# A change to a kernel

A Trainium2 kernel in raw Bass. Each change is traced through the code before it is run; then its result is given, and at the end why.

## The inputs

From the reference program:

~~~python
D_MODEL = 1024
BATCH = 1
SEQ = 256
DEPTH = 1
CHUNK = 64
Q_BLOCK = 128
MEM_LEN = 256
EPS = 1e-6
MLA_HEADS = 4
MLA_Q_RANK = 256
MLA_KV_RANK = 128
MLA_NOPE = 64
MLA_ROPE = 32
MLA_V = 128
ROPE_THETA = 10000.0
FOX_HEADS = 4
FOX_DIM = 64
CHK_HEADS = 4
CHK_DIM = 64
CHK_LEFT = 8
BAND = (CHK_LEFT + 1) * CHUNK
REL_MAX = 128
REL_SIZE = (CHUNK - 1) + REL_MAX + 1
A_WIDTH = MLA_HEADS * MLA_V
B_WIDTH = FOX_HEADS * FOX_DIM
C_WIDTH = CHK_HEADS * CHK_DIM
MIX_WIDTH = A_WIDTH + B_WIDTH + C_WIDTH
IN_SIZES = (MLA_Q_RANK, MLA_KV_RANK, MLA_ROPE,
            B_WIDTH, B_WIDTH, B_WIDTH, FOX_HEADS,
            C_WIDTH, C_WIDTH, C_WIDTH)
IN_WIDTH = sum(IN_SIZES)
IN_SPLIT_POINTS = tuple(int(v) for v in np.cumsum(IN_SIZES)[:-1])
CROSS_HEADS = 4
CROSS_DIM = 128
CROSS_WIDTH = CROSS_HEADS * CROSS_DIM
FFN_HIDDEN = ((-(-(8 * D_MODEL) // 3) + 255) // 256) * 256
DEPTH_2 = 2
N_EVEN = (DEPTH_2 + 1) // 2
N_ODD = DEPTH_2 // 2
GM_GROUPS = 4
GM_CH = D_MODEL // 8
def setup_inputs(seed=0):
    out = dict(first_inputs(seed))
    for name, value in second_inputs(seed + 1).items():
        if name != "x":
            out[name + "_2"] = value
    return out
def setup_inputs(seed=0):
    import zlib
    import numpy as np
    out = dict(_drawn_inputs(seed))
    spreads = {}
    factors = {'norm_cross': 8.0,
     'norm_mem': 6.01,
     'norm_mix_2': 5.898,
     'norm_ffn_2': 38.6,
     'ev_g_v_2': 41.723,
     'ev_b_s_2': 30.842,
     'ev_pool_scale_2': 22.169,
     'od_lam_q1_2': 64.0,
     'od_lam_k1_2': 64.0,
     'od_lam_q2_2': 131.375,
     'od_lam_k2_2': 7.397,
     'od_g_sub_2': 200.0,
     'final_norm_2': 22.5,
     'norm_ffn': 5.046}
    for name, (base, spread) in spreads.items():
        noise = np.random.default_rng([zlib.crc32(name.encode()), seed]).standard_normal(out[name].shape)
        drawn = base * np.exp(spread * noise) if base else spread * noise
        out[name] = jnp.asarray(drawn.astype(out[name].dtype))
    for name, factor in factors.items():
        out[name] = (out[name] * factor).astype(out[name].dtype)
    return out
~~~

## The kernel

This version passes the check below. Parts that the changes do not touch are left out, as marked.

~~~python
from contextlib import ExitStack
import numpy as np
import concourse.bass as bass
from concourse import mybir
P = 128
D = 1024
KT = D // P
T = 256
NB = T // P
EPS = 1e-6
NEG = -1e30
MLA_H, NOPE, ROPE, MLA_V = 4, 64, 32, 128
QK = NOPE + ROPE
FFN = 2816
FT = FFN // P
HEADS8, TOPK, NKEYS = 8, 16, 128
SETS = 2 * HEADS8
TILES = NKEYS
SUB = 2.0 ** -40
SUB_MAX = 2.0 ** 26
SUM_MAX = 3.4028234663852886e38 * SUB * SUB
LAM_INIT = 0.8 - 0.6 * float(np.exp(-0.3))
WINDOWS = (2, 4, 8, 16)
F32 = mybir.dt.float32
I32 = mybir.dt.int32
U32 = mybir.dt.uint32
F32R = mybir.dt.float32r
ALU = mybir.AluOpType
ACT = mybir.ActivationFunctionType
AX = mybir.AxisListType.X
SLOTS = 3
SLOT = 4096
E_SLOTS = 3
STEP = 6
CANDS = 16 + 7 * 8 + 8
# ... lines 36 to 43 stand in the diff
FILLERS = {("y", 0): 11, ("cross", 1): 8, ("ffn", 1): 8, ("mix_0", 0): 18, ("peer_0", 1): 10, ("sub", 0): 18, ("peer_1", 1): 10,
           "mix_1": 20, ("gu", 0): 6, ("probs", 0): 6, ("probs", 6): 6, ("probs", 8): 9, ("values", 4): 5, ("values", 6): 5, ("values", 15): 5}
COLS = {}
_at = 0
for _name, _n in (("norm_mix", 8), ("q_norm", 2), ("kv_norm", 1), ("out_norm", 8), ("norm_cross", 8),
                  ("norm_mem", 8), ("norm_ffn", 8), ("final_norm", 8), ("ada_b", 96),
                  ("norm_mix_2", 16), ("norm_ffn_2", 16), ("g_v", 4), ("pool_scale", 4), ("b_s", 4),
                  ("g_sub", 1), ("final_norm_2", 8), ("f_bias", 4)):
    COLS[_name] = (_at, _n)
    _at += _n
NCOLS = _at
def _plan():
    order = [("win", i) for i in range(5)] + [("mla",), ("ck",), ("cv",), ("wo", 0), ("wo", 1), ("wcq",), ("wco",)]
    order += [("gu", i) for i in range(FT // 2)] + [("down", i) for i in range(6)]
    order += [("ev", 0), ("ev", 1), ("ev", 2), ("evs",), ("evo", 0), ("evo", 1)] + [("pq", 0, i) for i in range(4)]
    order += [("od", i) for i in range(6)] + [("odo", 0), ("odo", 1)] + [("pq", 1, i) for i in range(4)]
    return order
STREAM = _plan()
WIN = (0, 416, 928, 1188, 1700, 1956)
IN_PARTS = [("gu", i) for i in range(FT // 2)] + [("down", i) for i in range(6)] + [("od", i) for i in range(1, 6)]
ADA_BLOCKS = 96
BLOCKS_BEHIND = {("wcq",): 3, ("gu", 0): 6, ("gu", 1): 5, ("ev", 0): 3, ("ev", 1): 3, ("pool",): 11, ("evs",): 9, ("evo", 1): 14}
BLOCKS_BEHIND |= {name: 3 for name in [("gu", i) for i in range(3, 11)] + [("down", i) for i in range(6)]}
BLOCKS_A = 59
BUFFER = [b % 3 if b < BLOCKS_A else (b - BLOCKS_A) % 7 for b in range(ADA_BLOCKS)]
assert sum(BLOCKS_BEHIND.values()) == ADA_BLOCKS
SIZE = {("mla",): 2 * 384 + 768, ("evs",): 1024, ("down", 5): 2048}
SIZE |= {("win", i): KT * (WIN[i + 1] - WIN[i]) for i in range(5)}
def gate_steps(g):
    every = range(GATE_TILES * KT * g // (T // GROUP), GATE_TILES * KT * (g + 1) // (T // GROUP))
# ... lines 74 to 77 left out
def program(nc, d, out):
    ctx = ExitStack()
    with ctx:
# ... lines 81 to 83 left out
        def sem(name):
            if name not in sems:
                sems[name] = ctx.enter_context(nc.semaphore(name))
            return sems[name]
        shared = (("HN", NB * D), ("HT", KT * T), ("ring", SLOTS * SLOT),
                  ("arena", T * NKEYS))
        with ExitStack() as whole_floats:
            hn_flat, ht_flat, ring, arena = [whole_floats.enter_context(nc.sbuf_tensor(name, [P, n], F32))[:, :] for name, n in shared]
# ... lines 92 to 98 left out
        HT = ht_flat.rearrange("p (k t) -> p k t", k=KT)
# ... lines 100 to 123 left out
        def r3(a, n):
            return a.rearrange("p (a b) -> p a b", a=n)
        w_high = r3(parts_r[:, 0:2 * SLOT], 2)
        ht_parts = [r3(parts_r[:, i * KT * T:(i + 1) * KT * T], KT) for i in (4, 5)]
# ... lines 128 to 222 left out
        pq_high = [r3(a, KT) for a in (act_parts_r[:, 0:KT * 256], hn_r, parts_r[:, ch.at - parts_at:ch.at - parts_at + KT * 256])]
        assert CHOICE_TILES * T >= KT * 256 and parts_at < ch.at <= parts_at + 3 * SLOT - KT * 256
        ht_c = [r3(behind_r[:, i * KT * T:(i + 1) * KT * T], KT) for i in range(2)]
# ... lines 226 to 243 left out
        def norm(src, dst, segs, junk=None):
            return dict(src=src, dst=dst, segs=segs, junk=junk or dst)
        whole = [(0, D)]
        NORMS = {
            "mix": norm(lambda b: X[:, b, :], lambda b: HN[:, b, :], whole),
            "mem": norm(lambda b: mem[:, b, :], lambda b: mem[:, b, :], whole,
                        lambda b: mem_t.rearrange("p k t -> p (k t)")[:, b * D:(b + 1) * D]),
            "lat": norm(lambda b: pa[:, b, 0:384], lambda b: lat_n[:, b, :], [(0, 256), (256, 384)]),
            "y": norm(lambda b: ymix[:, b, :], lambda b: HN[:, b, :], [(0, 512), (512, 768), (768, 1024)]),
            "cross": norm(lambda b: X[:, b, :], lambda b: HN[:, b, :], whole),
            "ffn": norm(lambda b: X[:, b, :], lambda b: HN[:, b, :], whole),
            "end1": norm(lambda b: X[:, b, :], lambda b: HN[:, b, :], whole),
            "mix_0": norm(lambda b: X[:, b, :], lambda b: HN[:, b, :], whole),
            "peer_0": norm(lambda b: X[:, b, :], lambda b: HN[:, b, :], whole),
            "mix_1": norm(lambda b: X[:, b, :], lambda b: HN[:, b, :], whole),
            "sub": norm(lambda b: do[:, b, :], lambda b: HN[:, b, :], [(128 * h, 128 * h + 128) for h in range(8)]),
            "peer_1": norm(lambda b: X[:, b, :], lambda b: HN[:, b, :], whole),
            "end2": norm(lambda b: X[:, b, :], lambda b: HN[:, b, :], whole),
# ... lines 262 to 277 left out
        def unit_of(kind, b, g=0):
# ... lines 279 to 284 left out
            elif kind == "fox":
                u["qk"] = []
                for h in PAIRED:
                    q = slice(64 * (h % 2), 64 * (h % 2) + 64)
# ... lines 289 to 296 left out
            elif kind == "chk":
                u["qk"] = []
                for h in PAIRED:
                    q = slice(64 * (h % 2), 64 * (h % 2) + 64)
# ... lines 301 to 309 left out
            else:
                u["qk"] = []
                for i in range(4):
                    h, q = 2 * g + i % 2, slice(64 * (i // 2), 64 * (i // 2) + 64)
# ... lines 314 to 331 left out
        def weights(name):
            s = chunk_no[name] % SLOTS
            return ring[:, s * SLOT:s * SLOT + SIZE.get(name, SLOT)]
# ... lines 335 to 350 left out
        def wait_drained(eng, name):
            i = tile_no[name]
            eng.wait_ge(sem(f"drained{i % 8}"), i // 8 + 1)
# ... lines 354 to 377 left out
        def _(pe):
# ... lines 379 to 394 left out
            def turned_in_parts(name, ht_ready=None):
                w = parts(name)
                for i in range(2):
# ... lines 398 to 400 left out
                    for j in range(2):
                        for k in range(KT):
                            if ht_ready is not None and i == j == k % 2 == 0:
                                pe.wait_ge(sem("ht_parts"), ht_ready + k // 2 + 1)
                            c = slice(i * 256 + j * P, i * 256 + (j + 1) * P)
                            mm = in_parts(t[:, j * T:(j + 1) * T], [p[:, k, c] for p in w], [h[:, k, :] for h in ht_parts], k == 0, k == KT - 1)
                    released[name] = publish(mm, (name, i))
            def rows_in_parts(name):
                pe.wait_ge(sem("ht_parts"), 8)
                w = parts(name)
                for b in range(NB):
                    t = claim((name, b))
                    for k in range(KT):
                        mm = in_parts(t, [h[:, k, b * P:(b + 1) * P] for h in ht_parts], [p[:, k, :] for p in w], k == 0, k == KT - 1)
                    released[name] = publish(mm, (name, b))
            def rows(chunk, name, src, w, n, nk=KT, norm=None, ready=None):
                for b in range(NB):
                    t = claim((name, b))
                    for k in range(nk):
                        if norm is not None and k % 4 == 0:
                            wait_drained(pe, (norm, b, k))
# ... lines 422 to 426 left out
            def turned(chunk, name, src, w, n, norm=None):
                for i in range(n // 256):
                    t = claim((name, i))
                    for j in range(2):
                        for k in range(KT):
                            if norm is not None and i == j == k % 4 == 0:
                                for b in range(NB):
                                    wait_drained(pe, (norm, b, k))
                            mm = pe.matmul(t[:, j * T:(j + 1) * T], w[:, k, i * 256 + j * P:i * 256 + (j + 1) * P],
                                           src[:, k, :], start=(k == 0), stop=(k == KT - 1))
                    released[chunk] = publish(mm, (name, i))
# ... lines 438 to 440 left out
            def turn(norm, nk=KT):
                n = NORMS[norm]
                for b in range(NB):
                    for i in range(0, nk, 4):
                        t = claim((norm, b, i))
                        if i == 0:
                            fill(t, (norm, b))
                            pe.wait_ge(sem("normed"), NB * n["no"] + b + 1)
                        for k in range(i, min(i + 4, nk)):
                            mm = pe.transpose(t[:, (k - i) * P:(k - i + 1) * P], n["dst"](b)[:, k * P:(k + 1) * P], ident)
                        publish(mm, (norm, b, i))
# ... lines 452 to 505 left out
            for i in range(5):
                wait_weights(pe, ("win", i))
                n = WIN[i + 1] - WIN[i]
                w = r3(weights(("win", i)), KT)
                (turned if i in (1, 3) else rows)(("win", i), ("win", i), HT, w, n, norm=None if i else "mix")
# ... lines 511 to 515 left out
            w = weights(("mla",))
            rows(("mla",), "mq", lat_t, r3(w[:, 0:768], 2), 384, 2, norm="lat")
# ... lines 518 to 524 left out
            turned(("ck",), "ck", mem_t, r3(weights(("ck",)), KT), 512, norm="mem")
# ... lines 526 to 529 left out
            rows(("cv",), "cv", mem_t, r3(weights(("cv",)), KT), 512)
# ... lines 531 to 536 left out
            for i in range(2):
                wait_weights(pe, ("wo", i))
                rows(("wo", i), ("wo", i), HT, r3(weights(("wo", i)), KT), 512, norm=None if i else "y")
            turn("cross")
            wait_weights(pe, ("wcq",))
            turned(("wcq",), "wcq", HT, r3(weights(("wcq",)), KT), 512, norm="cross")
# ... lines 543 to 548 left out
            w = r3(weights(("wco",)), 4)
# ... lines 550 to 558 left out
                turned_in_parts(("gu", i), ht_ready=0 if i == 0 else None)
            down = [claim(("down", b, half)) for b in range(NB) for half in range(2)]
            for c in range(6):
                if c == 5:
                    spread("end1", diag_f)
                name = ("down", c)
                nk = 4 if c < 5 else 2
                w = parts(name, nk)
                pe.wait_ge(sem("act_ready"), (4 * c + nk) // 2)
                for k in range(nk):
                    kt = 4 * c + k
                    for b in range(NB):
                        for half in range(2):
                            mm = in_parts(down[2 * b + half], [a[:, kt, b * P:(b + 1) * P] for a in (act_high, act_low)],
                                          [p[:, k, half * 512:(half + 1) * 512] for p in w], kt == 0, kt == FT - 1)
                            if kt == FT - 1:
                                released[name] = publish(mm, ("down", b, half))
                if c < 5:
                    mm.then_inc(sem("down_read"), 1)
                    released[name] = (sem("down_read"), c + 1)
            def experts(l):
                turn(f"peer_{l}")
                def key_scores(h):
                    pe.wait_ge(sem("stored"), STORED[f"pq_{l}_{h}"])
                    t = claim((f"sc_{l}", h))
                    for s in range(2):
                        for b in range(NB):
                            mm = pe.matmul(t[:, (2 * s + b) * P:(2 * s + b + 1) * P], pq_t[:, 2 * h + s, b * P:(b + 1) * P],
                                           keys_t[:, 2 * h + s, :], start=True, stop=True)
                    publish(mm, (f"sc_{l}", h))
# ... lines 589 to 608 stand in the diff
                        pe.wait_ge(sem("keys_loaded"), 16 * (l + 1))
                    if h != 1:
                        key_scores(max(h - 1, 0))
                key_scores(HEADS8 - 1)
                for bank in range(8):
                    pe.wait_ge(sem(f"drained{bank}"), (len(tile_no) - 1 - bank) // 8 + 1)
                def early_scores(n, steps):
                    if 0 in steps:
                        pe.wait_ge(sem(f"early_u{n % P_SLOTS}_arrived"), 16 * (l * len(range(n % P_SLOTS, EARLY, P_SLOTS)) + n // P_SLOTS + 1))
                        if n >= 2:
                            pe.wait_ge(sem("early_kept"), l * EARLY + n - 1)
                    for k in steps:
                        mm = pe.matmul(ps[:, 4 + n % 2, 0:T], pre_u[:, n % P_SLOTS, k * P:(k + 1) * P], HT[:, k, :],
                                       start=(k == 0), stop=(k == KT - 1))
                    if KT - 1 in steps:
                        mm.then_inc(sem("expert_scored"), 1)
                for n in range(AFTER_CHOICE):
                    early_scores(n, range(KT))
                pe.wait_ge(sem("early_kept"), l * EARLY + AFTER_CHOICE)
                pe.wait_ge(sem("chosen"), l + 1)
                for b in range(NB):
                    t = claim((f"slots_{l}", b))
                    for a in range(3):
                        mm = pe.transpose(t[:, a * P:(a + 1) * P], chosen[:, a, b, :], ident)
                    publish(mm, (f"slots_{l}", b))
                for bank in range(8):
                    pe.wait_ge(sem(f"drained{bank}"), (len(tile_no) - 1 - bank) // 8 + 1)
                for n in range(AFTER_CHOICE, CHOICE_TILES):
                    early_scores(n, range(KT))
                def gate_products(g):
# ... lines 639 to 654 left out
                def expert_scores(j, ready):
                    pe.wait_ge(sem("expert_u"), ready)
                    for k in range(KT):
                        c = slice(k * P, (k + 1) * P)
# ... lines 659 to 661 left out
                def expert_values(j, ready, first=False, last=False, low=None):
# ... lines 663 to 665 left out
                    for b in range(NB):
                        for half in range(2):
                            t, c = slice(b * P, (b + 1) * P), slice(half * 512, (half + 1) * 512)
# ... lines 669 to 694 left out
            turned(("ev", 0), ("ev", 0), HT, r3(weights(("ev", 0)), KT), 512, norm="mix_0")
            for i in (1, 2):
                wait_weights(pe, ("ev", i))
                rows(("ev", i), ("ev", i), HT, r3(weights(("ev", i)), KT), 512)
# ... lines 699 to 701 left out
            w = weights(("evs",))
# ... lines 703 to 729 left out
            for i in range(2):
                wait_weights(pe, ("evo", i))
                rows(("evo", i), ("evo", i), HT, r3(weights(("evo", i)), KT), 512, ready=None if i else even_ready)
# ... lines 733 to 737 left out
            rows(("od", 0), ("od", 0), HT, r3(weights(("od", 0)), KT), 512, norm="mix_1")
# ... lines 739 to 748 left out
            for i in range(2):
                wait_weights(pe, ("odo", i))
                rows(("odo", i), ("odo", i), HT, r3(weights(("odo", i)), KT), 512, norm=None if i else "sub")
# ... lines 752 to 758 left out
        def _(act):
            own = [0]
            def step(ins):
                own[0] += 1
                ins.then_inc(sem("act_steps"), 1)
            def settle():
                act.wait_ge(sem("act_steps"), own[0])
# ... lines 766 to 787 left out
            def gain_second(name, g, shift):
                for i in range(0, KT, 4):
                    t = wait_tile(act, (name, 1, i))
                    for k in range(i, i + 4):
                        ins = act.activation(HT[:, k, P:2 * P], t[:, (k - i) * P:(k - i + 1) * P], ACT.Identity,
# ... lines 793 to 796 left out
            def store(dst, name, func=ACT.Copy, src=None):
                t = wait_tile(act, name)
                ins = act.activation(dst, t if src is None else src(t), func)
# ... lines 800 to 806 left out
            def put(dst, name, func=ACT.Copy, src=None):
                store(dst, name, func, src)
                name_of_last[0] = name
            def high_part(name):
# ... lines 811 to 815 left out
                act.activation(weights_high(name), weights(name), ACT.Copy).then_inc(sem("weights_high"), 1)
# ... lines 817 to 869 left out
            for name, dst in (("mq_t", mq_t), ("mk_t", mk_t)):
                for b in range(NB):
                    put(dst[0:QK, :, b * P:(b + 1) * P], (name, b, 0), src=lambda t: r3(t[0:QK, :], 4))
# ... lines 873 to 914 left out
                if b:
                    act.wait_ge(sem("end_means"), 1)
                    act.activation(newton[:, 8:10], newton[:, 0:2], ACT.Sqrt).then_inc(sem("end_rooted"), 1)
                act.wait_ge(sem("x_rows"), b + 1)
                settle()
                act.activation(HN[:, b, :], x_rows[:, b, :], ACT.Square, accum_out=ss[:, mix + b:mix + b + 1]).then_inc(sem("end_squares"), 1)
            act.wait_ge(sem("end_means"), 2)
            act.activation(newton[:, 24:26], newton[:, 16:18], ACT.Sqrt).then_inc(sem("end_rooted"), 1)
            act.sem_inc(sem("rooted"), 2 * NB)
            sub = NORMS["sub"]
            def sub_squares(b):
                act.wait_ge(sem("y_ready"), 2 + b)
                for i, (lo, hi) in enumerate(sub["segs"]):
                    c = sub["col"] + 8 * b + i
                    step(act.activation(HN[:, b, lo:hi], do[:, b, lo:hi], ACT.Square, accum_out=ss[:, c:c + 1]))
            def sub_root(b):
                c = slice(sub["col"] + 8 * b, sub["col"] + 8 * b + 8)
                settle()
                act.activation(rms[:, c], ss[:, c], ACT.Sqrt, bias=vec[:, 58:59], scale=1.0 / P).then_inc(sem("rooted"), 1)
            def experts(l):
                root(f"peer_{l}", f"mix_{l}")
                gain_second(f"peer_{l}", gain_of(l, 4), mod(l, 3))
                def put_queries(h):
                    put(pq_t[:, 2 * h:2 * h + 2].rearrange("p a t -> p (a t)"), ((("pq", l, h // 2), h % 2), 0))
                    stored(f"pq_{l}_{h}")
                def put_scores(h):
                    put(sc[:, 2 * h:2 * h + 2].rearrange("p s b n -> p (s b n)"), (f"sc_{l}", h))
                    stored(f"sc_{l}_{h}")
                def query_weights_high(h):
# ... lines 944 to 959 stand in the diff
                    dst = early[:, n] if n < CHOICE_TILES else meanwhile[:, n - CHOICE_TILES]
                    act.activation(dst, ps[:, 4 + n % 2, 0:T], ACT.Gelu).then_inc(sem("early_kept"), 1)
                for n in range(AFTER_EXP):
                    keep_scores(n)
                act.wait_ge(sem("gate_in"), l + 1)
                act.activation(chosen_h[:, 2], fin_v.rearrange("p (h b) k -> p h b k", b=NB), ACT.Exp).then_inc(sem("gate_exp"), 1)
                for n in range(AFTER_EXP, CHOICE_TILES):
                    keep_scores(n)
                act.wait_ge(sem("slots"), 2 * l + 2)
                for g in range(NG):
                    act.wait_ge(sem("gates_made"), l * NG + g + 1)
                    act.activation(gates[:, g * GROUP:(g + 1) * GROUP, :], r3(ps[:, 6 + g % 2, :], GROUP)[:, :, CHOICE_TILES:], ACT.Copy)\
                       .then_inc(sem("gates_stored"), 1)
                    for n, steps in gate_steps(g):
                        if KT - 1 in steps:
                            keep_scores(n)
                    if g == NG - 6:
                        act.wait_ge(sem("expert_v0_arrived"), 16 * (l * len(range(0, TILES, E_SLOTS)) + 1))
                        act.activation(exp_vh[:, 0], exp_v[:, 0], ACT.Copy).then_inc(sem("early_v_high"), 1)
                for n in range(1, EARLY + 1):
                    act.wait_ge(sem(f"expert_v{n % E_SLOTS}_arrived"), 16 * (l * len(range(n % E_SLOTS, TILES, E_SLOTS)) + n // E_SLOTS + 1))
                    if n >= 2:
                        act.wait_ge(sem("expert_used"), l * (TILES + 1) + n)
                    act.activation(exp_vh[:, n % 2], exp_v[:, n % E_SLOTS], ACT.Copy).then_inc(sem("early_v_high"), 1)
                    if SPLIT_AT <= n < SPLIT_AT + KT:
                        k = n - SPLIT_AT
                        act.activation(ht_high[:, k], HT[:, k], ACT.Copy).then_inc(sem("ht_high"), 1)
                    if n == G2_AT + 2:
                        act.wait_ge(sem("g2_spread"), l + 1)
                        act.activation(g2_row, ps[:, 6:8, :].rearrange("p a n -> p (a n)"), ACT.Copy).then_inc(sem("g2_row"), 1)
# ... lines 990 to 1034 left out
            for a, (name, dst) in enumerate((("dq_t", dq_t), ("dk_t", dk_t))):
                for b in range(NB):
                    for h in (0, 4):
                        put(dst[:, h:h + 4, b * P:(b + 1) * P], (name, b, h), src=lambda t: r3(t, 4))
# ... lines 1039 to 1052 left out
        def _(dve):
            own = [0]
            def step(ins):
                own[0] += 1
                ins.then_inc(sem("dve_steps"), 1)
            def settle(but=0):
                if own[0] > but:
                    dve.wait_ge(sem("dve_steps"), own[0] - but)
            def minus_two_over_rms(name, b):
# ... lines 1062 to 1064 left out
                c = slice(n["col"] + b * ns, n["col"] + (b + 1) * ns)
# ... lines 1066 to 1082 left out
                    step(dve.scalar_tensor_tensor(out=r, in0=ss[:, c], scalar=SUM_MAX, in1=r, op0=ALU.is_le, op1=ALU.mult))
                    settle()
                return n, ns, r
            def scale_block(name, b):
                n, ns, r = minus_two_over_rms(name, b)
                for i, (lo, hi) in enumerate(n["segs"]):
                    ins = dve.tensor_scalar(n["dst"](b)[:, lo:hi], n["src"](b)[:, lo:hi], r[:, i:i + 1], -0.5, ALU.mult, ALU.mult)
                    if i == ns - 1:
                        ins.then_inc(sem("normed"), 1)
                    else:
                        step(ins)
            def scale(name, blocks=range(NB)):
                for b in blocks:
                    scale_block(name, b)
            def gain(name, dst, g, shift=None, nk=KT):
                ins = None
                for b in range(NB if shift is None else 1):
                    for i in range(0, nk, 4):
                        j = min(i + 4, nk)
                        t = wait_tile(dve, (name, b, i))
                        if shift is None:
                            part = dst[:, i:j, b * P:(b + 1) * P]
                            ins = dve.tensor_tensor(part, r3(t[:, 0:(j - i) * P], j - i), bc(g[:, i:j], P), ALU.mult)
                        else:
                            for k in range(i, j):
                                ins = dve.tensor_scalar(dst[:, k, b * P:(b + 1) * P], t[:, (k - i) * P:(k - i + 1) * P], g[:, k:k + 1],
                                                        shift[:, k:k + 1], ALU.mult, ALU.add)
                                if k < j - 1:
                                    step(ins)
                        drained(ins, (name, b, i))
# ... lines 1113 to 1129 stand in the diff
            def wait_own_tile(name):
                i = tile_no[name]
                dve.wait_ge(sem(f"drained{i % 8}"), i // 8 + 1)
            def add_to_x(tiles, row=None, norm=None):
                for n, ((b, half), name) in enumerate(tiles):
                    t = wait_tile(dve, name)
                    part = X[:, b, half * 512:(half + 1) * 512]
                    if row is None:
                        drained(dve.tensor_tensor(part, part, t, ALU.add), name)
                    else:
                        tmp = hn_flat[:, (2 * b + half) * 512:(2 * b + half + 1) * 512]
                        drained(dve.tensor_tensor(tmp, t, row[:, half * 512:(half + 1) * 512], ALU.mult), name)
                        wait_own_tile(name)
                        step(dve.tensor_tensor(part, part, tmp, ALU.add))
                    if half == 1:
                        for tile_ in range(n + 1):
                            wait_own_tile(tiles[tile_][1])
                        settle()
                        dve.sem_inc(sem("x_ready"), 1)
                        if b == 0 and norm is not None:
                            scale_block(norm, 0)
            def soft(u):
                k = u["no"] % 3
                for half in range(2):
                    t = wait_tile(dve, ("s", u["no"], half))
                    dst = u["s"][:, 2 * half:2 * half + 2, :]
                    if u["mask"] is None:
                        ins = dve.tensor_scalar(dst, r3(t, 2), u["scale"], None, ALU.mult)
                    else:
                        if isinstance(u["mask"], str):
# ... lines 1160 to 1162 left out
                        ins = dve.scalar_tensor_tensor(out=dst, in0=r3(t, 2), scalar=u["scale"], in1=mask, op0=ALU.mult, op1=ALU.add)
# ... lines 1164 to 1166 left out
            def weigh(u):
# ... lines 1168 to 1178 left out
                if u["kind"] in ("fox", "chk"):
                    dst = u["out"].rearrange("p (a b n) -> p b a n", a=2, b=2)
                    src = t[:, 0:n].rearrange("p (b a n) -> p b a n", a=2, b=2)
                    w = w.rearrange("p (b a) -> p b a", b=2).unsqueeze(3).to_broadcast([P, 2, 2, u["dv"]])
                else:
                    dst = r3(u["out"] if u["kind"] != "diff" else dtmp[:, k, :], 4)
                    src, w = r3(t[:, 0:n], 4), bc(w, u["dv"])
                drained(dve.tensor_tensor(dst, src, w, ALU.mult), ("o", u["no"]))
# ... lines 1187 to 1220 left out
            def diagonal(name, dst, v, n=8, factor=1.0):
                settle()
                dve.scalar_tensor_tensor(out=r3(dst[:, 0:n * P], n), in0=ident.unsqueeze(1).to_broadcast([P, n, P]), scalar=factor,
                                         in1=bc(v, P), op0=ALU.mult, op1=ALU.mult).then_inc(sem("diag"), 1)
            def rotate(dst1, dst2, x1, x2, c, s, tmp):
# ... lines 1226 to 1229 left out
                step(dve.tensor_tensor(dst1, tmp[0], tmp[1], ALU.subtract))
# ... lines 1231 to 1236 left out
            gain("mix", HT, col("norm_mix"))
# ... lines 1238 to 1271 left out
            step(dve.scalar_tensor_tensor(out=fz[:, 1], in0=fz[:, 0], scalar=0.0, in1=fz[:, 3], op0=ALU.min, op1=ALU.subtract))
# ... lines 1273 to 1281 left out
            gain("y", HT, col("out_norm"))
            add_to_x([((b, i), (("wo", i), b)) for i in range(2) for b in range(NB)], norm="cross")
            scale("cross", [1])
            gain("cross", HT, col("norm_cross"))
# ... lines 1286 to 1293 left out
            add_to_x([((b, half), ("wco", b, half)) for b in range(NB) for half in range(2)], norm="ffn")
            scale("ffn", [1])
            gain("ffn", HT, col("norm_ffn"))
            split_ht()
            for i in range(FT // 2):
# ... lines 1299 to 1302 left out
                pair = slice(2 * i, 2 * i + 2)
                step(dve.tensor_copy(act_high[:, pair], act_f[:, i % 2]))
                settle()
                dve.tensor_tensor(act_low[:, pair], act_f[:, i % 2], act_high[:, pair].bitcast(F32), ALU.subtract).then_inc(sem("act_ready"), 1)
# ... lines 1307 to 1325 left out
            def end_times_row(b):
                for half in range(2):
                    c = slice(half * 512, (half + 1) * 512)
# ... lines 1329 to 1348 left out
                m, root_, r, sq = [newton[:, 16 * b + i:16 * b + i + 2] for i in (0, 8, 10, 12)]
                dve.wait_ge(sem("end_rooted"), b + 1)
                step(dve.reciprocal(r, root_))
                settle()
                step(dve.tensor_tensor(sq, r, r, ALU.mult))
                settle()
                step(dve.tensor_tensor(sq, sq, m, ALU.mult))
                settle()
                step(dve.scalar_tensor_tensor(out=r, in0=sq, scalar=-3.0, in1=r, op0=ALU.add, op1=ALU.mult))
                settle()
                dve.tensor_scalar(HN[:, b, :], x_rows[:, b, :], r[:, 1:2], -0.5, ALU.mult, ALU.mult).then_inc(sem("normed"), 1)
            dve.sem_inc(sem("normed"), NB)
            mix_gain = mod_gain(col("norm_mix_2", 0, 8), 0, 1)
            end_add(0)
            end_times_row(0)
            end_add(1)
            end_means(0)
            end_times_row(1)
            end_scale(0)
            end_means(1)
            end_scale(1)
            def end_rows(name, dst):
                for b in range(NB):
                    r = minus_two_over_rms(name, b)[2]
                    for half in range(2):
                        c = slice(half * 512, (half + 1) * 512)
                        step(dve.scalar_tensor_tensor(out=dst[:, b, c], in0=X[:, b, c], scalar=r, in1=ps[:, 6 + half, :], op0=ALU.mult, op1=ALU.mult))
                    settle()
                    dve.sem_inc(sem("x_ready"), 1)
            def experts(l):
# ... lines 1379 to 1387 stand in the diff
                    for op in range(5):
                        for src, rest, v, at_ in chains:
                            settle(others)
                            if op == 0:
                                ins = dve.max(v[:, lo], src)
                            elif op == 1:
                                ins = dve.max_index(at_[:, lo], v[:, lo], src)
                            elif op == 2:
                                ins = dve.match_replace(rest, v[:, lo], src, 4 * NEG)
                            elif op == 3:
                                ins = dve.max(v[:, hi], rest)
                            else:
                                ins = dve.max_index(at_[:, hi], v[:, hi], rest)
                            step(ins)
                    settle()
                for i in range(4):
                    m = slice(4 * i, 4 * i + 4)
                    for h in (2 * i, 2 * i + 1):
                        dve.wait_ge(sem("stored"), STORED[f"sc_{l}_{h}"])
                        best_16([(sc[:, 2 * h + a, b, :], sw[:, a, b, :], top_v[:, a, 2 * h + b], top_i[:, a, 2 * h + b])
                                 for a in range(2) for b in range(NB)])
                    v0, v1 = top_v[:, 0, m], top_v[:, 1, m]
                    step(dve.tensor_tensor(cand[:, m, 0:16], v0[:, :, 0:1].to_broadcast([P, 4, TOPK]), v1, ALU.add))
                    step(dve.tensor_tensor(cand[:, m, 16:72].rearrange("p m (i j) -> p m i j", j=8),
                                           v0[:, :, 1:8].unsqueeze(3).to_broadcast([P, 4, 7, 8]),
                                           v1[:, :, 0:8].unsqueeze(2).to_broadcast([P, 4, 7, 8]), ALU.add))
                    step(dve.tensor_tensor(cand[:, m, 72:80], v0[:, :, 8:16], v1[:, :, 0:1].to_broadcast([P, 4, 8]), ALU.add))
                    step(dve.tensor_copy(top_f[:, :, m], top_i[:, :, m]))
                    settle()
                    best_16([(cand[:, n, :], cw[:, n, :], fin_v[:, n], fin_p[:, TOPK * n:TOPK * (n + 1)]) for n in range(4 * i, 4 * i + 4)])
                    step(dve.tensor_copy(gsum[:, 0, m], fin_v[:, m, 0]))
                    q = slice(64 * i, 64 * i + 64)
# ... lines 1420 to 1425 left out
                    step(dve.tensor_tensor(fin_v[:, m], fin_v[:, m], bc(gsum[:, 0, m], TOPK), ALU.subtract))
# ... lines 1427 to 1489 left out
                def high(dst, src):
                    return dve.tensor_copy(dst, src)
                def low(dst, src, h):
                    return dve.tensor_tensor(dst, src, h.bitcast(F32), ALU.subtract)
# ... lines 1494 to 1505 left out
                def split_ht_part(k):
                    dve.wait_ge(sem("ht_high"), l * KT + k + 1)
                    ins = low(ht_low[:, k], HT[:, k], ht_high[:, k])
# ... lines 1509 to 1607 left out
            gain("mix_0", HT, mix_gain, mod(0, 0))
# ... lines 1609 to 1617 left out
            w = weights(("evs",))
# ... lines 1619 to 1631 left out
            for b in range(NB):
                step(dve.tensor_scalar(vn[:, b, :], vg[:, b, :], bnv[:, b, 0:1], bnv[:, b, 3:4], ALU.subtract, ALU.mult))
# ... lines 1634 to 1643 left out
            for b in range(NB):
                c = slice(b * P, (b + 1) * P)
                part = HT[:, 0:4, c]
# ... lines 1647 to 1651 left out
            for g in range(0, 4, 2):
                t = wait_tile(dve, ("mixed", g))
                drained(dve.tensor_tensor(HT[:, 4 + g:6 + g, :], r3(t, 2), bc(col("pool_scale", g, 2), T), ALU.mult), ("mixed", g))
            wait_own_tile(("mixed", 2))
            dve.sem_inc(sem("h_ready"), 1)
# ... lines 1657 to 1663 left out
            gain("mix_1", HT, g, mod(1, 0))
            for half in (0, 4):
                wait_drained(dve, ("mix_1", 1, half))
            split_ht()
# ... lines 1668 to 1679 left out
            step(dve.tensor_scalar(ang[:, 1], ang[:, 1], magic, None, ALU.subtract))
# ... lines 1681 to 1707 left out
            step(dve.tensor_tensor(vec[:, 57:58], lam2[:, 1:2], lam2[:, 0:1], ALU.subtract))
            settle()
            for i in (2, 3):
                step(dve.tensor_scalar(coef[:, i:i + 1], vec[:, 57:58], LAM_INIT, None, ALU.subtract))
# ... lines 1712 to 1737 left out
            gain("sub", HT, vec[:, 56:57].to_broadcast([P, 8]))
            dve.wait_ge(sem("stored"), STORED["g1_1"])
            add_to_x([((b, i), (("odo", i), b)) for i in range(2) for b in range(NB)],
                     rt3.rearrange("p a n -> p (a n)"), "peer_1")
            experts(1)
            dve.wait_ge(sem("end_spread"), 1)
            end_rows("end2", HN)
        @block.gpsimd
        def _(pool):
            own = [0]
            def step(ins):
                own[0] += 1
                ins.then_inc(sem("pool_steps"), 1)
            def settle(but=0):
                pool.wait_ge(sem("pool_steps"), own[0] - but)
            def pick(l, i):
                m, q = slice(4 * i, 4 * i + 4), slice(64 * i, 64 * i + 64)
                pool.wait_ge(sem("picks"), POOL_GROUPS * l + i + 1)
                for a in range(2):
                    e = eq[:, i % 2, a].rearrange("p (m k n) -> p m k n", m=4, k=TOPK)
                    step(pool.tensor_tensor(e, e, top_f[:, a, m].unsqueeze(2).to_broadcast([P, 4, TOPK, TOPK]), ALU.mult))
                for n in (8, 4, 2):
                    for a in range(2):
                        e = r3(eq[:, i % 2, a], 64)
                        settle(1)
                        step(pool.tensor_tensor(e[:, :, 0:n], e[:, :, 0:n], e[:, :, n:2 * n], ALU.add))
                for a in range(2):
                    e = eq[:, i % 2, a].rearrange("p (h b k n) -> p h b k n", h=2, b=NB, n=TOPK)
                    settle(1 + a)
                    for b in range(NB):
                        step(pool.tensor_tensor(chosen_h[:, a, 2 * i:2 * i + 2, b], e[:, :, b, :, 0], e[:, :, b, :, 1], ALU.add))
                settle()
# ... lines 1770 to 1780 stand in the diff
                pool.wait_ge(sem("slots"), NB * (l + 1))
                for g in range(NG):
                    if g >= 2:
                        pool.wait_ge(sem("gates_made"), l * NG + g - 1)
                    t = g * GROUP + GROUP - 1
                    pool.tensor_scalar(hot[:, g % 2, 1, GROUP - 1, :], iota, slots_t[:, 1, t:t + 1], slots_t[:, 2, t:t + 1],
                                       ALU.is_equal, ALU.mult).then_inc(sem("hot_last"), 1)
        @block.sync
        def _(sp):
            for b in range(NB):
                sp.dma_start(X[:, b, :], d["x"][:, b * D:(b + 1) * D]).then_inc(sem(f"x_loaded{b}"), 16)
            sp.dma_start(cols[:, :], d["cols"]).then_inc(sem("consts"), 16)
            sp.dma_start(ident, d["perm"][:, 0:P]).then_inc(sem("consts"), 16)
            sp.dma_start(iota, d["perm"][:, P:2 * P]).then_inc(sem("consts"), 16)
            def load(i):
                name = STREAM[i]
                if i >= SLOTS:
                    s, v = released[STREAM[i - SLOTS]]
                    sp.wait_ge(s, v)
                sp.dma_start(weights(name), d["stream"][i, :, 0:SIZE.get(name, SLOT)]).then_inc(sem(f"arrived{i % SLOTS}"), 16)
            def load_experts(l):
                base = l * TILES
                base_v = l * (TILES + 1)
                u, v = d["experts_u"][l], d["experts_v"][l]
                def fetch_early(n):
                    if n >= P_SLOTS:
                        sp.wait_ge(sem("expert_scored"), base + n - P_SLOTS + 1)
                    sp.dma_start(pre_u[:, n % P_SLOTS], u[n]).then_inc(sem(f"early_u{n % P_SLOTS}_arrived"), 16)
                def fetch_u(s, src, free=None):
# ... lines 1810 to 1818 left out
                def chunk_read(i):
                    s, v = released[("pq", l, i)]
# ... lines 1821 to 1875 left out
            for i in range(2, len(STREAM)):
# ... lines 1877 to 1888 left out
                if name == ("ck",):
                    sp.wait_ge(sem("h_ready"), H_READY["mem"])
# ... lines 1891 to 1894 left out
                if name in (("pq", 0, 3), ("pq", 1, 3)):
                    load_experts(name[1])
                if name == ("pq", 0, 3):
# ... lines 1898 to 1904 left out
H_READY = {n: i + 1 for i, n in enumerate(("mix", "lat", "mem", "y", "cross", "ffn", "mix_0", "even_y", "peer_0", "mix_1", "sub", "peer_1"))}
X_READY = {n: NB * (i + 1) for i, n in enumerate(("wo", "wco", "down", "end1", "mix_0", "peer_0", "mix_1", "peer_1", "end2"))}
def head_stores(l):
    return [f"pq_{l}_0", f"sc_{l}_0", f"pq_{l}_1"] + [n for h in range(2, HEADS8) for n in (f"pq_{l}_{h}", f"sc_{l}_{h - 1}")] + [f"sc_{l}_{HEADS8 - 1}"]
# ... lines 1909 to 1914 left out
def _layout(a):
# ... lines 1916 to 1920 left out
    for i, name in enumerate(STREAM):
        kind, j = name[0], name[1] if len(name) > 1 else 0
        c = slice(512 * j, 512 * j + 512)
# ... lines 1924 to 1947 left out
        elif kind == "pq":
# ... lines 1949 to 2006 left out
~~~

## The check

Each version is built for the chip and then run in the instruction-level simulator with its race detector on. The run must end, and the outputs must be finite and agree with the reference within bounds. A version can fail by a data race, a semaphore race, a deadlock, NaN or inf, wrong values, a read of memory that it has not written, or a refusal by the build. The simulator fills memory that was never written with NaN and refuses most reads of bytes that still belong to an earlier tile. The race detector takes semaphore waits and drains, with what follows from them, as order. Queue order serves between TensorE's matmuls and transposes, except in the row-tile case below; on another engine it does not order a compute instruction's write after an earlier compute instruction's read, whatever the distance. It also counts as data races, when nothing orders them, two engines on one PSUM bank and 32-partition quadrant, reads included; two matmuls from different row tiles of one tiling mode into one bank and quadrant; and two Pool instructions in which different Q7 cores both read or both write the same 16 partitions, the cores being counted from each operand's start partition. A wait on an engine's compute instruction covers its earlier compute instructions. Most reads of SBUF or PSUM bytes last written under another tensor's name are refused, padding included.

## Change 1, to the kernel above

~~~diff
--- before.py
+++ after.py
@@ -36,8 +36,9 @@
 GROUP = 4
 P_SLOTS = 4
 POOL_GROUPS = 3
+PLAIN_HEADS = 2
 CHOICE_TILES, GATE_TILES = 14, 12
-AFTER_CHOICE, AFTER_EXP = 12, 8
+AFTER_CHOICE, AFTER_EXP = 12, 10
 FIRST, SPLIT_AT, G2_AT = 2, 14, 24
 EARLY = CHOICE_TILES + GATE_TILES
 LATE = TILES - EARLY
@@ -589,20 +590,18 @@
                 def queries_in_parts(h):
                     name, j = ("pq", l, h // 2), h % 2
                     t = claim(((name, j), 0))
-                    pe.wait_ge(sem("pq_low"), l * (HEADS8 - 1) + h)
+                    pe.wait_ge(sem("pq_low"), l * (HEADS8 - PLAIN_HEADS) + h - PLAIN_HEADS + 1)
                     high, low = pq_high[h % 3], r3(weights_low(name), KT)[:, :, j * 256:(j + 1) * 256]
                     for i in range(2):
                         c = slice(i * P, (i + 1) * P)
                         for k in range(KT):
-                            if h == 1 and i == k % 2 == 0:
-                                pe.wait_ge(sem("choice_ht"), l * 4 + k // 2 + 1)
                             mm = in_parts(t[:, i * T:(i + 1) * T], (high[:, k, c], low[:, k, c]), [x[:, k, :] for x in ht_c], k == 0, k == KT - 1)
                     released[name] = publish(mm, ((name, j), 0))
                 for h in range(HEADS8):
-                    if h == 0:
-                        name = ("pq", l, 0)
+                    if h < PLAIN_HEADS:
+                        name, j = ("pq", l, h // 2), h % 2
                         wait_weights(pe, name)
-                        turned(name, (name, 0), HT, r3(weights(name), KT)[:, :, 0:256], 256, norm=f"peer_{l}")
+                        turned(name, (name, j), HT, r3(weights(name), KT)[:, :, j * 256:(j + 1) * 256], 256, norm=None if h else f"peer_{l}")
                     else:
                         queries_in_parts(h)
                     if h == 0:
@@ -944,16 +943,20 @@
                     name, j = ("pq", l, h // 2), h % 2
                     wait_weights(act, name)
                     act.activation(pq_high[h % 3], r3(weights(name), KT)[:, :, j * 256:(j + 1) * 256], ACT.Copy).then_inc(sem("pq_high"), 1)
-                query_weights_high(1)
-                query_weights_high(2)
+                act.wait_ge(sem("h_ready"), H_READY[f"peer_{l}"])
+                for q in range(4):
+                    k = slice(2 * q, 2 * q + 2)
+                    act.activation(ht_c[0][:, k], HT[:, k], ACT.Copy).then_inc(sem("choice_high"), 1)
+                for h in range(PLAIN_HEADS, PLAIN_HEADS + 2):
+                    query_weights_high(h)
                 for h in range(HEADS8):
                     put_queries(h)
-                    if 1 <= h < HEADS8 - 3:
+                    if PLAIN_HEADS <= h < HEADS8 - 3:
                         query_weights_high(h + 3)
                     if h != 1:
                         put_scores(max(h - 1, 0))
                     if h == 0:
-                        query_weights_high(3)
+                        query_weights_high(PLAIN_HEADS + 2)
                 put_scores(HEADS8 - 1)
                 def keep_scores(n):
                     act.wait_ge(sem("expert_scored"), l * TILES + n + 1)
@@ -1113,17 +1116,17 @@
                 wait_own_tile((name, b, i))
                 settle()
                 dve.sem_inc(sem("h_ready"), 1)
-            def split_ht(dst=ht_parts, signal="ht_parts"):
+            def split_ht():
                 quarter = [slice(2 * q, 2 * q + 2) for q in range(4)]
-                step(dve.tensor_copy(dst[0][:, quarter[0]], HT[:, quarter[0]]))
+                step(dve.tensor_copy(ht_parts[0][:, quarter[0]], HT[:, quarter[0]]))
                 for q in range(4):
                     if q < 3:
-                        step(dve.tensor_copy(dst[0][:, quarter[q + 1]], HT[:, quarter[q + 1]]))
+                        step(dve.tensor_copy(ht_parts[0][:, quarter[q + 1]], HT[:, quarter[q + 1]]))
                         settle(1)
                     else:
                         settle()
                     k = quarter[q]
-                    dve.tensor_tensor(dst[1][:, k], HT[:, k], dst[0][:, k].bitcast(F32), ALU.subtract).then_inc(sem(signal), 1)
+                    dve.tensor_tensor(ht_parts[1][:, k], HT[:, k], ht_parts[0][:, k].bitcast(F32), ALU.subtract).then_inc(sem("ht_parts"), 1)
             def low_part(name):
                 dve.wait_ge(sem("weights_high"), split_no[name] + 1)
                 dve.tensor_tensor(weights_low(name), weights(name), weights_high(name).bitcast(F32), ALU.subtract).then_inc(sem("weights_low"), 1)
@@ -1379,9 +1382,10 @@
                 g = mod_gain(col("norm_ffn_2", 8 * l, 8), l, 4)
                 scale(f"peer_{l}", [1])
                 gain(f"peer_{l}", HT, g, mod(l, 3))
-                for half in (0, 4):
-                    wait_drained(dve, (f"peer_{l}", 1, half))
-                split_ht(ht_c, "choice_ht")
+                for q in range(4):
+                    k = slice(2 * q, 2 * q + 2)
+                    dve.wait_ge(sem("choice_high"), 4 * l + q + 1)
+                    dve.tensor_tensor(ht_c[1][:, k], HT[:, k], ht_c[0][:, k].bitcast(F32), ALU.subtract).then_inc(sem("choice_ht"), 1)
                 lo, hi = slice(0, 8), slice(8, 16)
                 def best_16(chains):
                     others = len(chains) - 1
@@ -1770,11 +1774,12 @@
                 pool.sem_inc(sem("picked"), 1)
             def query_weights_low(l, h):
                 name, c = ("pq", l, h // 2), slice(256 * (h % 2), 256 * (h % 2) + 256)
-                pool.wait_ge(sem("pq_high"), l * (HEADS8 - 1) + h)
+                pool.wait_ge(sem("pq_high"), l * (HEADS8 - PLAIN_HEADS) + h - PLAIN_HEADS + 1)
                 pool.tensor_tensor(r3(weights_low(name), KT)[:, :, c], r3(weights(name), KT)[:, :, c], pq_high[h % 3].bitcast(F32),
                                    ALU.subtract).then_inc(sem("pq_low"), 1)
             for l in range(2):
-                for h in range(1, HEADS8):
+                pool.wait_ge(sem("choice_ht"), 4 * (l + 1))
+                for h in range(PLAIN_HEADS, HEADS8):
                     query_weights_low(l, h)
                 for i in range(POOL_GROUPS):
                     pick(l, i)
~~~

### Trace

1. The diff in order.
 - Constants: `PLAIN_HEADS = 2` is new; `AFTER_EXP` goes from 8 to 10.
 - TensorE: the `pq_low` target is renumbered, the per-quarter `choice_ht` wait is removed, and heads 0 and 1 use `turned` on `HT` and the raw chunk `("pq", l, 0)`.
 - ScalarE: waits for `h_ready`, then writes `ht_c[0]` from `HT` in four quarters with `choice_high`; weight parts start at head 2.
 - VectorE: `split_ht` loses its arguments.
 - VectorE in `experts`: two `wait_drained` calls are replaced by `choice_high` waits, and only `ht_c[1]` is written there.
 - GpSimd: a new `choice_ht` wait; `query_weights_low` runs for heads 2 to 7 with renumbered `pq_high` targets.

2. `AFTER_EXP`. ScalarE runs `keep_scores(0..9)`, then waits on `gate_in`. TensorE issues `early_scores` 0 to 11 before it waits on `chosen`; tile n needs only `early_kept` of n - 1. Tile 9 needs 8 kept, and ten results can be kept without the gate. TensorE's wait for 12 kept needs tiles 10 and 11, which ScalarE keeps after the exponential, as it did with 8. No cycle appears in the printed lines.

3. `pq_high` and `pq_low` counts. ScalarE issues heads 2 and 3 first, head 4 after `put_scores(0)`, then in the loop h = 2, 3, 4 gives heads 5, 6, 7. That is six per layer, in order. GpSimd waits for `l * 6 + h - 1`: head 2 needs 1, head 5 needs 4, head 7 needs 6; in layer 1 these are 7, 10 and 12. GpSimd gives six `pq_low` increments in the same order, and TensorE uses the same formula. The counts close.

4. Reuse of `pq_high[h % 3]`. Head 2 takes index 2, head 3 index 0, head 4 index 1. Head 5 rewrites index 2 after `put_queries(2)`, which waits on TensorE's head 2 tile; TensorE had itself waited for GpSimd's low part of head 2. Head 6 follows `put_queries(3)` and head 7 follows `put_queries(4)`. Index 0, `act_parts_r`, is now written earlier than before. Its other users stand in omitted lines, but the write follows `h_ready` of `peer_l`, after the previous stage's X update. Nothing printed contradicts it.

5. The plain head 1. `turned(name, (name, j), ...)` with n = 256 claims `((name, 1), 0)`, exactly the tile that `put_queries(1)` reads. The weights slice is columns 256 to 511 of each k. `norm=None` drops a wait, but head 0 with `norm=f"peer_{l}"` already waited for the drained tiles of both blocks at k = 0 and k = 4 on TensorE. `released[("pq", l, 0)]` ends as head 1's publish, so chunk 3 cannot replace chunk 0 early. ScalarE and GpSimd no longer read chunk 0. This closes.

6. Does removing TensorE's `choice_ht` wait expose `ht_c`? The first user is head 2, behind `pq_low`. GpSimd's new `pool.wait_ge(sem("choice_ht"), 4 * (l + 1))` precedes that increment: 4 in layer 0, 8 in layer 1. VectorE gives four per layer, each behind `choice_high`, so the ScalarE half is covered by transitivity. This closes.

7. Is there a waiting cycle in the handover? ScalarE waits on `h_ready`, which VectorE issues at the end of `gain`, before its first `choice_high` wait. VectorE then waits on ScalarE's copies, GpSimd on VectorE, TensorE's head 2 on GpSimd. Heads 0 and 1 do not need GpSimd. No cycle.

8. Operands. ScalarE reads an SBUF [128, 2, 256] float32 slice and writes the same shape into `ht_c[0]`, a rounded-float view, as the existing `ht_high` copy does. VectorE keeps the same subtraction operands, including `.bitcast(F32)`. These are legal for both engines.

9. Who writes the `HT` that ScalarE now reads? `HT[:, k]` spans tokens 0 to 255. Tokens 0 to 127 come from VectorE: with a shift, `gain` runs `range(NB if shift is None else 1)`, so only b = 0. Its end, `wait_own_tile((name, b, i))`, `settle()`, `dve.sem_inc(sem("h_ready"), 1)`, puts that half before ScalarE's new wait.

10. Tokens 128 to 255 come from ScalarE itself: `gain_second` issues `act.activation(HT[:, k, P:2 * P], ...)` for k = 0 to 7, just before the new code. Does `h_ready` cover these? VectorE waits for TensorE's tiles `(peer, 0, 0)` and `(peer, 0, 4)`, and for its own drains of them. Nothing in `gain` waits for ScalarE's drains of `(peer, 1, 0)` or `(peer, 1, 4)`. TensorE's publication of block 1 comes before `gain_second`, so it does not cover those writes either. The wait can therefore be met while the block 1 activations are still in flight.

11. Could another wait supply the order? The old code had `wait_drained(dve, (f"peer_{l}", 1, half))` for halves 0 and 4 ahead of the split; the diff deletes both and puts no counterpart on ScalarE. Between `gain_second` and the first copy the printed ScalarE lines hold definitions and the `h_ready` wait, with no `settle()`. Lines 793 to 796, the tail of `gain_second`, are omitted, so a wait inside it cannot be excluded outright. The call for the next half waits on a TensorE tile, which still leaves k = 4 to 7 unordered unless the hidden tail waits.

12. Is ScalarE's queue order enough for this read after write? Between compute instructions the check counts queue order on TensorE only, the row-tile case apart, and elsewhere takes waits and drains. The Trainium skill's VectorE page reports that a same-engine read after write without a semaphore reads stale values, including a ScalarE accumulator output used as the next operation's scale. The kernel's own ScalarE code agrees: `sub_root` calls `settle()` before reading `ss` written on the same engine. At q = 3 the copy reads k = 6 and 7, written only a few instructions earlier, and quarters 0 to 2 overlap the other columns alike. By the printed lines these pairs are unordered.

13. Correction of a possible extension to VectorE: its own read of `HT` in the subtraction is covered, since `choice_high` comes from a ScalarE instruction after those writes, and a wait on it covers earlier ones. TensorE's plain heads use drained waits. The exposed reads are ScalarE's four copies alone.

14. Weighing. Counters, chunk release, tile names and buffer rotation close. One fault remains: ScalarE copies block 1 of `HT` without waiting for its own `gain_second` writes. It is met in layer 0, on every schedule of the detector, before any value comparison. Stale values would follow only if the data itself were late. The forecast is a data race; the main doubt is the omitted tail of `gain_second`.

Verdict before the run: it fails with a data race (chance of passing: 23 in 100).

### Result

The version failed with a data race.

~~~text
RaceCondition: Single-core race (core 0)
READ(HT) without proper synchronization with prior op WRITE(HT) which is Activation instruction #179, but this READ is only synchronized with Activation instructions through #178.
Prior Instruction I-7578 : ACT Activation wait:S[filled7]>=19 out=[dt.float32@HT_set+128:[[2048, 128], [1, 128]]] in=[dt.float32@ps_set+3584:[[4096, 128], [1, 128]], dt.float32@MOD_set+24:[[96, 128], [1, 1]], dt.float32@vec_set+8:[[64, 128], [1, 1]], 0] func=ActivationFunctionType.Identity  update:S[act_steps]++1
Current Instruction I-7588 : ACT Activation wait:S[h_ready]>=9 out=[dt.float32r@arena_behind_set:[[6880, 128], [1, 512]]] in=[dt.float32@HT_set:[[2048, 128], [1, 512]], 0, 1, 0] func=ActivationFunctionType.Copy  update:S[choice_high]++1
~~~

## Trying a fix

Steps 10 to 12 found this fault. Write #179, `HT_set+128`, is `gain_second`'s k = 0 activation; the read is the first quarter's copy, held by `h_ready` >= 9 and synchronized only through #178. ScalarE needs the two drained waits removed from VectorE, covering all eight columns.

~~~diff
--- before.py
+++ after.py
@@ -945,4 +945,6 @@
                     act.activation(pq_high[h % 3], r3(weights(name), KT)[:, :, j * 256:(j + 1) * 256], ACT.Copy).then_inc(sem("pq_high"), 1)
                 act.wait_ge(sem("h_ready"), H_READY[f"peer_{l}"])
+                for half in (0, 4):
+                    wait_drained(act, (f"peer_{l}", 1, half))
                 for q in range(4):
                     k = slice(2 * q, 2 * q + 2)
~~~

The drains of `(peer_l, 1, 0)` and `(peer_l, 1, 4)` likely sit on the last activation of each half, so these waits cover every block 1 write of `HT`. TensorE already waits for the same drains, and they need nothing later from ScalarE, so no cycle arises. The remaining risk is a hidden overlap in left-out buffer definitions, above all `early` tiles 8 and 9, kept sooner under `AFTER_EXP = 10`, or the earlier write into `act_parts_r`. A pass is more likely than not. Chance of passing: 80 in 100.

The patched version passed the check.

The run confirms that the two drained waits order the reported pair, and the check found no second fault behind it; the patched version was not run on a chip. The forecast's placement of the drains on each half's last activation was a guess at left-out lines, marked likely. The patch cures the fault and keeps the whole change. It gives up only starting ScalarE's copies while its own block 1 writes are in flight.

## Why change 1 failed

The deciding rule is the check's: outside TensorE, a read after a write needs a wait or a drain, and ScalarE's queue order gives none. The kernel's own `settle()` in `sub_root` follows it.

Before the change VectorE made both parts of `HT`, after `wait_drained(dve, (f"peer_{l}", 1, half))` for both halves.

Harm on a chip is unclear. The stale same-engine reads on the Trainium skill's VectorE page were measured between consecutive operations, and one intervening VectorE operation removed them. Here other activations lie between each write and its read, so stale values are not shown for these pairs; only the missing order is.

The trace in hindsight. The forecast was right, and by the real cause. Steps 9, 10 and 12 decided it.

Step 11 understates the exposure with "still leaves k = 4 to 7 unordered": the reported write is k = 0, so the tile wait for the next half did not cover that write either. Step 12 then includes all quarters.

Step 11's doubt about the omitted tail of `gain_second` is settled: no wait there ordered the k = 0 write. Step 4 left the other users of `act_parts_r` to omitted lines; the patched version keeps that placement, and `AFTER_EXP = 10`, and passed. The counts in steps 3 and 6 recount correctly: six per layer, and 4 then 8.

To carry over. When a read moves to another engine, list every writer of the bytes, the reader's own engine included, and check that the order which the waits deleted at the old reader gave is supplied at the new one, by counterparts or by other waits; a signal raised for one half of a buffer does not cover the other half when another engine writes that half and the signalling engine has not waited for those writes.
